# A change to a kernel

A Trainium2 kernel in raw Bass. Each change is traced through the code before it is run; then its result is given, and at the end why.

## The inputs

From the reference program:

~~~python
D_MODEL = 1024
BATCH = 1
SEQ = 256
DEPTH = 2
CHUNK = 64
N_META = 16
N_PAD = CHUNK - N_META
N_MIXERS = 2
RMS_EPS = 1e-6
L2_EPS = 1e-6
GDN_QK_HEADS = 8
GDN_V_HEADS = 16
GDN_HEAD_DIM = 128
GDN_CONV = 4
GDN_KEY_DIM = GDN_QK_HEADS * GDN_HEAD_DIM
GDN_VAL_DIM = GDN_V_HEADS * GDN_HEAD_DIM
GDN_QKV_DIM = 2 * GDN_KEY_DIM + GDN_VAL_DIM
GDN_IN = GDN_QKV_DIM + GDN_VAL_DIM + 2 * GDN_V_HEADS
ML_HEADS = 4
ML_QK_DIM = 128
ML_V_DIM = 256
ML_GATE_CAP = 15.0
ML_QK_TOT = ML_HEADS * ML_QK_DIM
ML_V_TOT = ML_HEADS * ML_V_DIM
ML_IN = 2 * ML_QK_TOT + 2 * ML_V_TOT + 2 * ML_HEADS
FFN_DIM = 2816
FFN_CONV = 3
N_GDN_LAYERS = (DEPTH + 1) // 2
N_ML_LAYERS = DEPTH // 2
DEPTH_2 = 1
MEM_LEN = 256
CHUNK_2 = 128
SG_GROUPS = 8
SG_GROUP_DIM = 64
SG_WIDTH = SG_GROUPS * SG_GROUP_DIM
MLA_HEADS = 8
MLA_NOPE = 64
MLA_ROPE = 32
MLA_V = 64
MLA_QK = MLA_NOPE + MLA_ROPE
MLA_Q_RANK = 384
MLA_KV_RANK = 256
MLA_WIDTH = MLA_HEADS * MLA_V
MEM_HEADS = 4
MEM_HEAD_DIM = 128
N_BRANCH = 3
def setup_inputs(seed=0):
    out = dict(first_inputs(seed))
    for name, value in second_inputs(seed + 1).items():
        if name != "x":
            out[name + "_2"] = value
    return out
def setup_inputs(seed=0):
    import zlib
    import numpy as np
    out = dict(_drawn_inputs(seed))
    spreads = {}
    factors = {'ffn_conv_b': 4.093,
     'ffn1_norm_2': 5.904,
     'mix_norm_2': 5.487,
     'b_gate_2': 8.0,
     'sg_ln_g_2': 22.352,
     'sg_ln_b_2': 47.763,
     'sg_b_2': 3.609,
     'mla_cq_norm_2': 8.0,
     'mla_ckv_norm_2': 8.0,
     'mla_q_norm_2': 8.0,
     'mla_k_norm_2': 8.0,
     'mem_norm_2': 8.0,
     'mem_q_norm_2': 8.0,
     'mem_k_norm_2': 8.0,
     'ffn2_norm_2': 6.057}
    for name, (base, spread) in spreads.items():
        noise = np.random.default_rng([zlib.crc32(name.encode()), seed]).standard_normal(out[name].shape)
        drawn = base * np.exp(spread * noise) if base else spread * noise
        out[name] = __import__('jax').numpy.asarray(drawn.astype(out[name].dtype))
    for name, factor in factors.items():
        out[name] = (out[name] * factor).astype(out[name].dtype)
    return out
~~~

## The kernel

This version passes the check below. Parts that the changes do not touch are left out, as marked.

~~~python
from contextlib import ExitStack
import numpy as np
import concourse.bass as bass
from concourse import mybir
F32 = mybir.dt.float32
F32R = mybir.dt.float32r
I32 = mybir.dt.int32
ALU = mybir.AluOpType
ACT = mybir.ActivationFunctionType
AX_X = mybir.AxisListType.X
P = 128
D = 1024
DB = D // P
SEQ = 256
META = 16
# ... lines 16 to 21 left out
MLA_H, NOPE, ROPE, QK = 8, 64, 32, 96
# ... lines 23 to 87 left out
CONST_COLS, PARAM_COLS = {}, {}
def columns(table, sizes):
    at = 0
# ... lines 91 to 107 left out
        self.pos, self.seen = {}, {}
# ... lines 109 to 114 left out
    def inc(self, ins, name, step=None):
        self.pos[name] = self.pos.get(name, 0) + 1
        if step is not None:
            key = (name, step)
            assert self.seen.get(key, self.pos[name]) == self.pos[name], key
            self.seen[key] = self.pos[name]
        self.seen[name] = max(self.seen.get(name, 0), self.pos[name])
        return ins.then_inc(self.sem(name), 1)
    def value(self, name, step, turn=0):
        per = self.counts.get(name, 1)
        at = per if step == "last" else self.counts.get((name, step), 1)
# ... lines 126 to 128 left out
    def at(self, name, step="last", turn=0):
        return self.sem(name), self.value(name, step, turn)
# ... lines 131 to 134 left out
def program(nc, x_t, meta_t, mem_t, positions, stream, consts, params, sg_w_t, sg_bias, out_t, counts):
    with ExitStack() as ctx:
# ... lines 137 to 141 left out
        S = Steps(make_sem, counts)
# ... lines 143 to 145 left out
        with nc.sbuf_tensor("w_spare", [P, 2 * SPLIT_SLOTS * SLOT], F32) as t:
            spare = t
# ... lines 148 to 159 left out
        ps = [ctx.enter_context(nc.psum_tensor(f"bank{i}", [P, 512], F32))[:, :] for i in range(8)]
# ... lines 161 to 163 left out
        def pm(name, col=0):
            at, _ = PARAM_COLS[name]
            return Pm[:, at + col:at + col + 1]
        def area(at, *shape, of=None):
            n = int(np.prod(shape))
            v = (work if of is None else of)[:, at:at + n]
            if len(shape) == 2:
                v = v.rearrange("p (a b) -> p a b", b=shape[1])
            if len(shape) == 3:
                v = v.rearrange("p (a b c) -> p a b c", b=shape[1], c=shape[2])
            return v
        ident, ones = cn("ident"), cn("ones")
# ... lines 176 to 179 left out
        x_in = [S.sem(f"x_in{half}") for half in range(2)]
# ... lines 181 to 190 left out
            def bank(self, m=0):
                return ps[(self.ph.product0 + self.at + m) % BANKS]
# ... lines 193 to 199 left out
        def split_slab(eng, which, s, ph=None, i=None):
# ... lines 201 to 204 left out
            if which == "hi":
# ... lines 206 to 208 left out
                eng.activation(w_hi[:, slot, 0:size], raw_w, ACT.Copy).then_inc(hi_done, 1)
            else:
                eng.wait_ge(hi_done, at(SLOTS, s + 1))
                eng.tensor_tensor(w_lo[:, slot, 0:size], raw_w, w_hi[:, slot, 0:size].bitcast(F32), ALU.subtract).then_inc(lo_done, 1)
# ... lines 213 to 217 left out
        def each_product(eng, name, size, body, table=None, turns=None, split=None, late=None, lag=0, between=None,
# ... lines 219 to 267 left out
            if turns >= 2:
                if table is not None:
                    eng.preload_act_table(table)
                with eng.Fori(0, turns) as i:
# ... lines 272 to 289 left out
        def stream_pe(pe, name, x, n, between=None, lead=0, after_block=None, after_lead=None):
# ... lines 291 to 342 left out
            if turns >= 2:
                with pe.Fori(0, turns) as i:
# ... lines 345 to 351 left out
        A_HI, A_LO = (area(A_AT + i * DB * A_STEP, DB, A_STEP, of=work_r) for i in range(2))
        A2_HI, A2_LO = (area(A2_AT + i * DB * SEQ, DB, SEQ, of=work_r) for i in range(2))
        STEPS = 8
        def split_act(act, use, src, hi, blocks, n, ready=None):
            S.begin("x_hi")
            per = blocks // STEPS
            for i in range(STEPS):
                if ready is not None:
                    ready(per * i + per - 1)
                k = slice(per * i, per * i + per)
                S.inc(act.activation(hi[:, k, 0:n], src[:, k, 0:n], ACT.Copy), "x_hi", i)
        def split_dve(dve, use, src, hi, lo, blocks, n):
            S.begin("x_lo")
            per = blocks // STEPS
            for i in range(STEPS):
                k = slice(per * i, per * i + per)
                dve.wait_ge(*S.at("x_hi", i, use))
                S.inc(dve.tensor_tensor(lo[:, k, 0:n], src[:, k, 0:n], hi[:, k, 0:n].bitcast(F32), ALU.subtract), "x_lo", i)
# ... lines 370 to 389 left out
        def norm_act(act, use, src, blocks, n, width, ready=None, kind="norm", table=True):
# ... lines 391 to 399 left out
            S.inc(act.activation(rms_of[kind][:, 1, 0:n], stat[kind][:, 0:n], ACT.Sqrt, bias=bias, scale=1.0 / width), f"{kind}_act", "rms")
# ... lines 401 to 458 left out
        def rown_act(act, use, squares, n, rows, scale, eps, table=True):
# ... lines 460 to 464 left out
            if use:
                act.wait_ge(*S.at("rown_dve", "rows", use - 1))
            S.inc(act.activation(rrow[0:rows, 1, 0:n], ps[5 if use == 3 else 4][0:rows, 0:n], ACT.Sqrt, bias=eps[0:rows, :], scale=scale), "rown_act", "root")
        def rown_dve(dve, use, n, rows):
            S.begin("rown_dve")
            dve.wait_ge(*S.at("rown_act", "root", use))
            S.inc(dve.reciprocal(rrow[0:rows, 0, 0:n], rrow[0:rows, 1, 0:n]), "rown_dve", "rows")
        def rown_pe(pe, use, sqr, blocks, per_row, n, rows):
# ... lines 473 to 477 left out
            for k in range(blocks):
                src = sqr(k)
                h = k // per_row
                mm = pe.matmul(ps[5 if use == 3 else 4][0:rows, 0:n], cn("row_of", 15 - h, rows)[0:src.shape[0], :], src,
# ... lines 482 to 499 left out
        par0 = 8704 + 8704
        mixw = mix[:, :, :].rearrange("p a b -> p (a b)")
        sqw = sq[:, :, :].rearrange("p a b -> p (a b)")
        names = ["vb", "nkbe", "ktl", "A0T", "attn", "X", "XT", "wT"]
        def tile4(v):
            return v.rearrange("p (a b) -> p a b", b=P)
        buf = {2: {n: area(par0 + 512 * i, 4, P) for i, n in enumerate(names)},
# ... lines 507 to 518 stand in the diff
        kn0, qn0 = (sqw[:, 1024 + 128 * i:1024 + 128 * (i + 1)].rearrange("p (a b) -> p a b", b=META) for i in range(2))
        obc = area(8704, HV, T)
        osq = area(8704 + 16 * T, HV, T)
        zs = sqw[:, 0:4 * T].rearrange("p (a b) -> p a b", b=T)
        hid_hi, hid_lo = (area(i * FB * T, FB, T, of=work_r) for i in range(2))
        hid1_hi, hid1_lo = (area(i * FB * SEQ, FB, SEQ, of=work_r) for i in range(2))
        f_at = 2 * FB * T
        raw = [area(f_at + i * 2 * (T + 2), 2, T + 2) for i in range(2)]
# ... lines 527 to 550 left out
        O_HI, O_LO = area(0, HV, T, of=work_r), area(8704 + 16 * T, HV, T, of=work_r)
        ML_HI, ML_LO = area(DB * T, DB, T, of=work_r), area(18108 + DB * T, DB, T, of=work_r)
# ... lines 553 to 562 left out
        def rows_log_act(act):
# ... lines 564 to 566 left out
            S.inc(act.activation(row[R_Y], row[R_Y], ACT.Exp, scale=-1.0), "rows_act")
# ... lines 568 to 570 left out
        def rows_sum_dve(dve):
# ... lines 572 to 581 left out
            for t0, c in TILES:
                S.inc(dve.tensor_scalar(row[R_EGL][:, t0:t0 + c], row[R_G][:, t0:t0 + c], row[R_G][:, t0 + c - 1:t0 + c], -1.0,
                                        ALU.subtract, ALU.mult), "rows_dve", "diff" if t0 == TILES[-1][0] else None)
# ... lines 585 to 588 left out
        def rows_last_dve(dve):
            dve.wait_ge(*S.at("rows_act", "exps"))
            S.inc(dve.scalar_tensor_tensor(out=row[R_NBEG], in0=row[R_BETA], scalar=-1.0, in1=row[R_EG], op0=ALU.mult, op1=ALU.mult),
                  "rows_dve", "rows")
        def rows_pe(pe):
            pe.wait_ge(*S.at("rows_dve", "rows"))
            for c, (t0, n) in enumerate(TILES):
                for q, r in enumerate((R_BETA, R_G, R_EGL, R_NBEG)):
                    mm = pe.transpose(PSB[0:n, (c * 4 + q) * HV:(c * 4 + q + 1) * HV], row[r][:, t0:t0 + n], ident[0:HV, 0:HV])
# ... lines 598 to 605 left out
        at, n = PARAM_COLS["gdn_conv"]
        gdn_taps = Pm[:, at:at + n].rearrange("p (b t) -> p b t", t=4)
        def qkv_act(act):
            def project(un):
# ... lines 610 to 612 left out
                act.activation(raw_c[:, un.j % 4, 3:T + 3], un.bank()[:, 0:T], ACT.Copy)
                un.free(act.activation(conv_y[:, un.j % 4, :], un.bank()[:, 0:T], ACT.Copy, scale=gdn_taps[:, un.u, 3:4]))
# ... lines 615 to 659 left out
        def qkv_pe(pe, slab):
            if slab == 7:
                rows_pe(pe)
            if slab == 4:
                pe.wait_ge(consts_in, 16)
            for k in (2 * slab - 8, 2 * slab - 7) if 4 <= slab < 12 else ():
                pe.wait_ge(S.sem("rown_squares"), k + 1)
                mm = pe.matmul(ps[4][0:16, 0:T], cn("row_of", 15 - k, 16), sqh[:, k, :], start=(k == 0), stop=(k == 15))
                if k == 15:
                    S.begin("rown_pe")
# ... lines 670 to 685 stand in the diff
        def two(v):
            return v.unsqueeze(2).broadcast_to([v.shape[0], v.shape[1], 2, v.shape[-1]])
        def by2(v):
            return v.rearrange("p (a b) n -> p a b n", b=2)
        def over(v, n):
            return v.unsqueeze(1).broadcast_to([v.shape[0], n, v.shape[-1]])
        def down(v, n):
            return v.unsqueeze(2).broadcast_to([v.shape[0], v.shape[1], n])
        def first_pool(pool):
            inc = lambda ins, step=None: S.inc(ins, "first_pool", step)
            pool.wait_ge(*S.at("rows_dve", "rows"))
# ... lines 697 to 700 left out
            pool.wait_ge(*S.at("rown_dve", "rows", 0))
# ... lines 702 to 708 left out
            for l in range(1, L0):
                if l == 1:
                    pool.wait_ge(*S.at("first_dve", "XT0"))
                else:
                    pool.wait_ge(*S.at("first_pe", f"Y{l - 1}"))
                inc(pool.tensor_tensor(c0["Am"], c0["A0T"], over(lvl[0:META, l, 0:META], HV), ALU.mult), f"Am{l}")
        def first_diff_dve(dve):
            dve.wait_ge(S.sem("first_rows_in"), 16)
            S.inc(dve.tensor_tensor(c0["dec"], bc0[0:META, 32:48, :], over(cn("causal")[0:META, 0:META], HV), ALU.add), "first_dve")
            S.own(dve, "first_dve")
            S.inc(dve.tensor_tensor(c0["dec"], c0["dec"], down(colv[0:META, 0, 1, :], META), ALU.subtract), "first_dve", "diff")
        def first_decay_dve(dve):
            dve.wait_ge(*S.at("first_act", "dec"))
            S.inc(dve.tensor_tensor(c0["decb"], c0["dec"], bc0[0:META, 16:32, :], ALU.mult), "first_dve", "decb")
# ... lines 723 to 728 left out
        def first_dve(dve):
# ... lines 730 to 733 left out
            kk, kq = (ps[6][0:META, 128 * i:128 * (i + 1)].rearrange("p (a b) -> p a b", b=META) for i in range(2))
            inc(dve.tensor_tensor(by2(c0["A0T"]), two(kk), by2(c0["decb"]), ALU.mult))
            own()
            inc(dve.tensor_tensor(c0["Y"], c0["A0T"], over(lvl[0:META, 0, 0:META], HV), ALU.mult))
            own()
            inc(dve.tensor_tensor(c0["XT"], over(ident[0:META, 0:META], HV), c0["Y"], ALU.subtract), "XT0")
            inc(dve.tensor_tensor(by2(c0["attn"]), two(kq), by2(c0["dec"]), ALU.mult), "attn")
            def values(half):
                dve.wait_ge(*S.at("first_pe", f"vtok{half}"))
                for b in (2 * half, 2 * half + 1):
                    inc(dve.tensor_tensor(vb0[0:META, 4 * b:4 * b + 4, :], tile4(ps[2 + b][0:META, :]),
                                          down(colv[0:META, 0, 0, 4 * b:4 * b + 4], P), ALU.mult), "vb" if b == 3 else None)
            for l in range(1, L0):
                if l < L0 - 1:
                    dve.wait_ge(*S.at("first_pe", f"XX{l}"))
                    inc(dve.tensor_tensor(c0["X"], c0["X"], ps[7][0:META, 256:512].rearrange("p (a b) -> p a b", b=META), ALU.subtract))
                dve.wait_ge(*S.at("first_pe", f"XXT{l}"))
                inc(dve.tensor_tensor(c0["XT"], c0["XT"], ps[6][0:META, 256:512].rearrange("p (a b) -> p a b", b=META), ALU.subtract), f"XT{l}")
                if l == 1:
                    for b in range(2):
                        kt = two(tile4(ps[b][0:META, :]))
                        inc(dve.tensor_tensor(by2(ktl0[0:META, 8 * b:8 * b + 8, :]), kt, by2(down(colv[0:META, 0, 2, 8 * b:8 * b + 8], P)), ALU.mult),
# ... lines 756 to 759 left out
            ahead_kn(dve, 0)
            ahead_diff(dve, 0)
            dve.wait_ge(*S.at("first_pe", "S"))
            for b in range(2):
                inc(dve.tensor_copy(St0[:, 4 * b:4 * b + 4, :], tile4(ps[b])), "S" if b else None)
        def first_decay_act(act):
            act.wait_ge(*S.at("first_dve", "diff"))
            S.inc(act.activation(c0["dec"], c0["dec"], ACT.Exp), "first_act", "dec")
# ... lines 768 to 774 stand in the diff
                act.wait_ge(*S.at("first_pe", f"Y{l}"))
                inc(act.activation(c0["Y"], ps[7][0:META, 0:256].rearrange("p (a b) -> p a b", b=META), ACT.Copy), f"Y{l}")
            act.wait_ge(*S.at("first_pe", "vn"))
            for b in range(4):
                inc(act.activation(vb0[0:META, 4 * b:4 * b + 4, :], tile4(ps[2 + b][0:META, :]), ACT.Copy), "vn" if b == 3 else None)
            ahead_exp(act, 0)
            act.wait_ge(*S.at("first_pe", "S"))
            for b in (2, 3):
                inc(act.activation(St0[:, 4 * b:4 * b + 4, :], tile4(ps[b]), ACT.Copy), "S" if b == 3 else None)
            act.wait_ge(*S.at("first_pe", "o"))
            inc(act.activation(qkv[:, 16:32, 0:META], ps[6][:, 0:256].rearrange("p (a b) -> p a b", b=META), ACT.Copy), "o")
        def first_pe(pe):
# ... lines 787 to 793 stand in the diff
                pe.matmul(small(6, 0, h), kn0[:, h, :], kn0[:, h, :], start=True, stop=True)
                mm = pe.matmul(small(6, 0, 8 + h), kn0[:, h, :], qn0[:, h, :], start=True, stop=True)
            inc(mm, "kq")
            def keys():
                pe.wait_ge(*S.at("qkv_act", turn=31 + CONV_AHEAD))
                for h in range(HQ):
                    mm = pe.transpose(ps[h // 4][0:META, h % 4 * P:(h % 4 + 1) * P], kn0[:, h, :], ident)
                inc(mm, "ktok")
            def values(half):
                for h in range(8 * half, 8 * half + 8):
                    mm = pe.transpose(ps[2 + h // 4][0:META, h % 4 * P:(h % 4 + 1) * P], qkv[:, 16 + h, 0:META], ident)
                inc(mm, f"vtok{half}")
            pe.wait_ge(*S.at("first_dve", "XT0"))
            for h in range(HV):
                mm = pe.transpose(small(7, 1, h), c0["XT"][:, h, :], ident[0:META, 0:META])
            inc(mm, "X")
            for l in range(1, L0):
                pe.wait_ge(*S.at("first_pool", f"Am{l}"))
                if l == 1:
                    pe.wait_ge(*S.at("first_act", "X"))
                pe.wait_ge(*S.at("first_dve", f"XT{l - 1}"))
                for h in range(HV):
                    mm = pe.matmul(small(7, 0, h), c0["Am"][:, h, :], c0["X"][:, h, :], start=True, stop=True)
                inc(mm, f"Y{l}")
                if l == 1:
                    keys()
                elif l == 2:
                    pe.wait_ge(*S.at("first_act", "masks"))
                    values(1)
                pe.wait_ge(*S.at("first_act", f"Y{l}"))
                if l < L0 - 1:
                    for h in range(HV):
                        mm = pe.matmul(small(7, 1, h), c0["XT"][:, h, :], c0["Y"][:, h, :], start=True, stop=True)
                    inc(mm, f"XX{l}")
                if l == 1:
                    pe.wait_ge(*S.at("first_dve", "attn"))
                for h in range(HV):
                    mm = pe.matmul(small(6, 1, h), c0["Y"][:, h, :], c0["XT"][:, h, :], start=True, stop=True)
# ... lines 832 to 834 left out
            pe.wait_ge(*S.at("first_dve", f"XT{L0 - 1}"))
            for h in range(HV):
                mm = pe.matmul(ps[2 + h // 4][0:META, h % 4 * P:(h % 4 + 1) * P], c0["XT"][:, h, :], vb0[0:META, h, :], start=True, stop=True)
# ... lines 838 to 842 left out
            for h in range(HV):
                mm = pe.matmul(ps[6][:, h * META:(h + 1) * META], vb0[0:META, h, :], c0["attn"][:, h, :], start=True, stop=True)
# ... lines 845 to 857 left out
        def ahead_diff(dve, t):
            for c in (1, 2):
                t0, n = TILES[c]
                S.inc(dve.tensor_tensor(buf[c]["dec"], bc[:, 8:12, t0:t0 + n], over(cn("causal")[:, 0:P], 4), ALU.add), "ahead_dve")
            for c in (1, 2):
                S.own(dve, "ahead_dve", t)
                g_col = colv[:, c, 1, :].rearrange("p (g h) -> p g h", h=4)[:, t, :]
                S.inc(dve.tensor_tensor(buf[c]["dec"], buf[c]["dec"], down(g_col, P), ALU.subtract), "ahead_dve", f"diff{c}")
        def ahead_v(act, t):
            S.begin("ahead_act")
            v = work[:, 16 * T:32 * T].rearrange("p (g h t) -> p g h t", h=4, t=T)[:, t, :, META:T]
            S.inc(act.activation(vs[:, :, META:T], v, ACT.Copy), "ahead_act", "v")
        def ahead_exp(act, t):
            for c in (1, 2):
                act.wait_ge(*S.at("ahead_dve", f"diff{c}", t))
                S.inc(act.activation(buf[c]["dec"], buf[c]["dec"], ACT.Exp), "ahead_act", f"dec{c}")
        def ahead_beta(pool, t):
            S.begin("ahead_pool")
            for c in (1, 2):
                t0, n = TILES[c]
# ... lines 878 to 889 stand in the diff
                pool.wait_ge(*S.at("scan_pool", "qd", g))
                fetch_gate_rows(pool, g + 1)
                fetch_norm_rows(pool, g + 1)
                ahead_beta(pool, g + 1)
        def group_dve(dve, g, last):
            inc = lambda ins, step=None: S.inc(ins, "scan_dve", step)
            own = lambda: S.own(dve, "scan_dve", g)
# ... lines 897 to 935 stand in the diff
                            attn(c)
# ... lines 937 to 946 stand in the diff
            dve.wait_ge(*S.at("scan_pe", "S", g))
            inc(dve.tensor_tensor(St2, St2, tile4(bank(1, 3)), ALU.add), "S")
        def group_act(act, g, last):
            inc = lambda ins, step=None: S.inc(ins, "scan_act", step)
            S.begin("scan_act")
# ... lines 952 to 972 stand in the diff
            for c in CHUNKS:
                t0, n = TILES[c]
                act.wait_ge(*S.at("scan_pe", f"vn{c}", g))
                inc(act.activation(buf[c]["X"], tile4(bank(c, 1)), ACT.Copy), f"vn{c}")
                if c == 1 and not last:
                    ahead_exp(act, g + 1)
                act.wait_ge(*S.at("scan_pe", f"o{c}", g))
                dst = work[:, 16 * T:32 * T].rearrange("p (g h t) -> p g h t", h=4, t=T)[:, g, :, t0:t0 + n]
                ins = act.activation(dst, tile4(bank(c, 2)), ACT.Copy)
                if c == 1:
                    inc(ins, "o1")
                else:
                    ins.then_inc(S.sem("group_out"), 1)
        def group_pe(pe, g):
            inc = lambda ins, step=None: S.inc(ins, "scan_pe", step)
            S.begin("scan_pe")
# ... lines 989 to 994 stand in the diff
                t0, n = TILES[c]
                for h in range(2):
                    mm = pe.matmul(bank(c, 0)[:, col(h)], kn[:, h, t0:t0 + n], kn[:, h, t0:t0 + n], start=True, stop=True)
                inc(mm, f"kk{c}")
            for c in CHUNKS:
                t0, n = TILES[c]
                for h in H4:
                    pe.transpose(bank(c, 1)[:, col(h)], vs[:, h, t0:t0 + n], ident)
                for h in range(2):
                    pe.matmul(bank(c, 3)[:, col(h)], kn[:, h, t0:t0 + n], qn[:, h, t0:t0 + n], start=True, stop=True)
                    pe.transpose(bank(c, 3)[:, col(2 + h)], kn[:, h, t0:t0 + n], ident)
# ... lines 1006 to 1045 stand in the diff
                for h in H4:
                    mm = pe.matmul(bank(c, 0)[:, col(h)], buf[c]["nkbe"][:, h, :], buf[c]["XT"][:, h, :], start=True, stop=True)
                inc(mm, f"wT{c}")
            for c in CHUNKS:
                B, state = buf[c], St if c == 1 else St2
                t0, n = TILES[c]
                pe.wait_ge(*S.at("scan_act", f"wT{c}", g))
                if c == 2:
                    pe.wait_ge(*S.at("scan_dve", "S", g))
                for h in H4:
                    pe.matmul(bank(c, 1)[:, col(h)], B["XT"][:, h, :], B["vb"][:, h, :], start=True, stop=False)
                    mm = pe.matmul(bank(c, 1)[:, col(h)], B["wT"][:, h, :], state[:, h, :], start=False, stop=True)
                inc(mm, f"vn{c}")
                pe.wait_ge(*S.at("scan_act", f"vn{c}", g))
                if c == 1:
                    for h in H4:
                        mm = pe.matmul(bank(c, 3)[:, col(h)], B["ktl"][:, h, :], B["X"][:, h, :], start=True, stop=True)
                    inc(mm, "S")
                pe.wait_ge(*S.at("scan_pool", "qd", g))
                for h in H4:
                    pe.matmul(bank(c, 2)[:, col(h)], state[:, h, :], qd[:, h, t0:t0 + n], start=True, stop=False)
                    mm = pe.matmul(bank(c, 2)[:, col(h)], B["X"][:, h, :], B["attn"][:, h, :], start=False, stop=True)
                inc(mm, f"o{c}")
        GROUPS = 4
# ... lines 1070 to 1097 stand in the diff
            eng.wait_ge(*S.at("scan_pool", turn=GROUPS - 1))
        def gate_pool(pool):
            pool.wait_ge(*S.at("rown_dve", "rows", 1))
            pool.dma_start(scr_o, rrow[:, 0, :]).then_inc(S.sem("o_rows_out"), 16)
            pool.wait_ge(S.sem("o_rows_out"), 16)
            pool.dma_start(obc, on_all(scr_o, 0, (T, HV), (1, T))).then_inc(S.sem("o_rows_in"), 16)
        def gate_act(act):
            def body(un):
# ... lines 1106 to 1108 left out
            def high(un):
# ... lines 1110 to 1112 left out
                ins = act.activation(O_HI[:, un.u, :], qkv[:, 16 + un.u, :], ACT.Copy)
# ... lines 1114 to 1116 left out
        def gate_dve(dve):
# ... lines 1118 to 1127 left out
            def low(pair):
                if pair == 0:
                    S.begin("x_lo")
                dve.wait_ge(*S.at("x_hi", pair, 2))
                k = slice(2 * pair, 2 * pair + 2)
                S.inc(dve.tensor_tensor(O_LO[:, k, :], qkv[:, 16 + 2 * pair:18 + 2 * pair, :], O_HI[:, k, :].bitcast(F32), ALU.subtract), "x_lo", pair)
# ... lines 1134 to 1136 left out
        def evac_mix_act(act, name, n):
            def body(un):
                un.ready(act)
                square(act, un.j, un.bank()[:, 0:n], n)
                un.free(act.activation(mix[:, un.j, 0:n], un.bank()[:, 0:n], ACT.Copy))
# ... lines 1142 to 1151 left out
        def conv_up_act(act, layer):
            taps, bias = ffn_params(layer)
            w = FED[layer]
            def project(un):
# ... lines 1156 to 1158 left out
                for m in range(2):
                    un.was_read(act, m)
                    S.inc(act.activation(y_gu[p2][:, m, 0:w], raw[p2][:, m, 2:w + 2], ACT.Identity, bias=bias[:, un.u, m:m + 1],
                                         scale=taps[:, un.u, m, 2:3]), "up_tap", m)
# ... lines 1163 to 1167 left out
            each_product(act, f"up{layer}", 2, project, ACT.Silu, split="hi", late=silu, lag=1,
                         tail=lambda: third_slab(act, "hi", f"down{layer}"))
# ... lines 1170 to 1192 left out
        def conv_up_pool(pool, layer):
            w, hi, lo = FED[layer], (hid_hi, hid1_hi)[layer], (hid_lo, hid1_lo)[layer]
            def body(un):
# ... lines 1196 to 1203 left out
                S.inc(pool.tensor_tensor(lo[:, un.u, :], h, hi[:, un.u, :].bitcast(F32), ALU.subtract), "up_pool")
            each_product(pool, f"up{layer}", 2, body)
        MG = Unit(PLAN["ml_gates"], 1, 0, 0, 0)
        def ml_rows_act(act):
            inc = lambda ins, step=None: S.inc(ins, "mlr_act", step)
            act.wait_ge(*S.at("mlr_dve", "raw"))
            inc(act.activation(mrow[M_Y], mrow[M_Y], ACT.Tanh, scale=1.0 / 15.0))
            inc(act.activation(mrow[M_LI], mrow[M_LI], ACT.Tanh, scale=1.0 / 15.0), "tanh")
# ... lines 1212 to 1214 left out
            inc(act.activation(mrow[M_E], mrow[M_E], ACT.Exp, scale=-15.0))
            S.own(act, "mlr_act")
            inc(act.activation(mrow[M_E], mrow[M_E], ACT.Ln, bias=1.0), "ln")
        def ml_floor_act(act):
            inc = lambda ins, step=None: S.inc(ins, "mlr_act", step)
            act.wait_ge(*S.at("mlr_dve", "m"))
            inc(act.activation(mrow[M_EM], mrow[M_T], ACT.Exp, scale=-1.0), "em")
# ... lines 1222 to 1232 left out
        def ml_decay_dve(dve):
# ... lines 1234 to 1239 left out
            inc(dve.tensor_tensor(mrow[M_C], mrow[M_T], mrow[M_E], ALU.subtract))
# ... lines 1241 to 1243 left out
            inc(dve.scalar_tensor_tensor(out=mrow[M_C], in0=mrow[M_LI], scalar=15.0, in1=mrow[M_B], op0=ALU.mult, op1=ALU.subtract), "c")
# ... lines 1245 to 1248 left out
        def ml_rows_pe(pe):
            pe.wait_ge(*S.at("mlr_dve", "c"))
            for c, (t0, n) in enumerate(TILES):
                mm = pe.transpose(PSB[0:n, c * ML_H:(c + 1) * ML_H], mrow[M_C][:, t0:t0 + n], ident[0:ML_H, 0:ML_H])
# ... lines 1253 to 1313 left out
        def ml_values_pe(pe, c):
# ... lines 1315 to 1317 left out
            for k in range(8):
                mm = pe.transpose(ps[4 + 2 * (c % 2) + k // 4][0:n, (k % 4) * P:(k % 4 + 1) * P], mlT[:, 8 + k, t0:t0 + n], ident)
                if k % 4 == 3:
                    S.inc(mm, "ml_pe", f"v{c}.{k // 4}")
        def ml_values_act(act, c):
            t0, n = TILES[c]
            for q in range(2):
                act.wait_ge(*S.at("ml_pe", f"v{c}.{q}"))
                S.inc(act.activation(v_tok[0:n, c, 4 * q:4 * q + 4, :], tile4(ps[4 + 2 * (c % 2) + q][0:n, :]), ACT.Copy), "ml_act", f"v{c}.{q}")
# ... lines 1327 to 1372 left out
        def ml_act(act):
# ... lines 1374 to 1376 left out
            def squares(h):
# ... lines 1378 to 1382 left out
                for m in range(2):
                    inc(act.activation(hT[:, 2 * h + m, :], ml_bank(h, 1 + m)[:, 0:T], ACT.Copy), f"raw{h}" if m else None)
                act.wait_ge(*S.at("ml_dve", f"den{h}"))
                inc(act.activation(den[h % 2][:, 1, :], den[h % 2][:, 0, :], ACT.Square, scale=DEN_SCALE), f"den_sq{h}")
            def root(h):
                act.wait_ge(*S.at("ml_pe", f"sums{h}"))
                inc(act.activation(mrms[:, h, :], ml_bank(h, 0)[:, 0:T], ACT.Sqrt, scale=1.0 / 256), f"root{h}")
            def high(h):
                for k in (2 * h, 2 * h + 1):
                    act.wait_ge(*S.at("mln_dve", k))
                    S.inc(act.activation(ML_HI[:, k, 0:MIXED[1]], hT[:, k, LIVE:T], ACT.Copy), "x_hi", k)
            S.begin("x_hi")
            for pair in ((0, 1), (2, 3)):
                for stage in (squares, root, high):
                    for h in pair:
# ... lines 1398 to 1404 left out
        def ml_dve(dve):
# ... lines 1406 to 1422 left out
            def scale(h):
# ... lines 1424 to 1430 left out
            def low(h):
                for k in (2 * h, 2 * h + 1):
                    dve.wait_ge(*S.at("x_hi", k, 5))
                    S.inc(dve.tensor_tensor(ML_LO[:, k, 0:MIXED[1]], hT[:, k, LIVE:T], ML_HI[:, k, 0:MIXED[1]].bitcast(F32), ALU.subtract), "x_lo", k)
# ... lines 1435 to 1439 left out
            scale(0)
            weights(2)
            scale(1)
# ... lines 1443 to 1448 left out
            scale(2)
            low(2)
            scale(3)
# ... lines 1452 to 1458 left out
        hid2_hi, hid2_lo = (area(keep_at + i * FB * SEQ, FB, SEQ, of=work_r) for i in range(2))
# ... lines 1460 to 1473 left out
        def mem_k_act(act, products):
            for j in products:
                un = Unit(PLAN["mem_k"], 1, j, 0, 0)
                un.ready(act)
                un.free(act.activation(kmem[:, j, :], un.bank()[:, 0:SEQ], ACT.Copy))
        def mem_v_act(act):
            for j in range(4):
                un = Unit(PLAN["mem_v"], 1, j, 0, 0)
                un.ready(act)
                un.free(act.activation(vmem[:, j % 2, j // 2 * SEQ:(j // 2 + 1) * SEQ], un.bank()[:, 0:SEQ], ACT.Copy))
# ... lines 1484 to 1598 left out
        def sg_pool(pool):
            pool.dma_start(Wsg, sg_w_t).then_inc(S.sem("sg_in"), 16)
            for half in range(2):
                pool.dma_start(sg_bt[64 * half:64 * half + 64, :, :],
                               bass.AP(sg_bias.tensor, half * P, [[0, 64], [2 * P, 4], [1, P]])).then_inc(S.sem("sg_in"), 16)
# ... lines 1604 to 1680 left out
        turned = [cqT[:, 0:2, :], ckvT]
# ... lines 1682 to 1762 left out
        def rope_turn_dve(dve, i):
            inc = lambda ins, step=None: S.inc(ins, "mla_dve", step)
            both = lambda v: v.unsqueeze(1).broadcast_to([QK, 2, SEQ])
# ... lines 1766 to 1781 left out
        def mla_pool(pool):
            pool.wait_ge(*S.at("rown_dve", "rows", 3))
# ... lines 1784 to 1797 left out
        def mem_rows_pool(pool):
            pool.wait_ge(*S.at("rown_dve", "rows", 2))
# ... lines 1800 to 1810 left out
        def scores_pe(pe, h):
            causal, rows, part, q, k, v, _ = head(h)
# ... lines 1813 to 1823 left out
        def turn_pe(pe, h):
            causal, rows, part, q, k, v, _ = head(h)
# ... lines 1826 to 1846 left out
        def softmax_dve(dve, h):
            causal, rows, part, q, k, v, _ = head(h)
            inc = lambda ins, step=None: S.inc(ins, "att_dve", step)
            own = lambda: S.own(dve, "att_dve")
            scale, end, st = rows ** -0.5, part[1][1], soft[:, h % 2]
# ... lines 1852 to 1868 left out
        def exp_act(act, h):
            causal, rows, part, q, k, v, _ = head(h)
            scale, st = rows ** -0.5, soft[:, h % 2]
# ... lines 1872 to 1977 left out
        def _(sp):
            sp.dma_start(hs[:, :, 0:META], meta_t.rearrange("(k p) t -> p k t", p=P)).then_inc(S.sem("meta_in"), 16)
            for half in range(2):
                rows = slice(half * D // 2, (half + 1) * D // 2)
                sp.dma_start(hs[:, half * DB // 2:(half + 1) * DB // 2, META:T],
                             x_t[rows, :].rearrange("(k p) t -> p k t", p=P)).then_inc(x_in[half], 16)
# ... lines 1984 to 1999 left out
        def _(pool):
# ... lines 2001 to 2022 left out
        def _(act):
# ... lines 2024 to 2123 left out
        def _(dve):
# ... lines 2125 to 2149 left out
            for half in range(2):
                dve.wait_ge(x_in[half], 16)
# ... lines 2152 to 2238 left out
        def _(pe):
# ... lines 2240 to 2262 left out
            pe.wait_ge(S.sem("group_out"), GROUPS + 1)
# ... lines 2264 to 2339 left out
        for at, src in places:
# ... lines 2341 to 2382 left out
def const_layout():
# ... lines 2384 to 2386 left out
        at, n = CONST_COLS[name]
# ... lines 2388 to 2401 left out
    half = ROPE // 2
# ... lines 2403 to 2422 left out
        at, n = PARAM_COLS[name]
# ... lines 2424 to 2462 left out
    for _ in range(2):
# ... lines 2464 to 2469 left out
~~~

## The check

Each version is built for the chip and then run in the instruction-level simulator with its race detector on. The run must end, and the outputs must be finite and agree with the reference within bounds. A version can fail by a data race, a semaphore race, a deadlock, NaN or inf, wrong values, a read of memory that it has not written, or a refusal by the build. The simulator fills memory that was never written with NaN and refuses most reads of bytes that still belong to an earlier tile.

## Change 1, to the kernel above

~~~diff
--- before.py
+++ after.py
@@ -507,12 +507,19 @@
                1: {n: tile4(mixw[:, 512 * i:512 * (i + 1)]) if i < 4 else tile4(sqw[:, 512 * (i - 4):512 * (i - 3)])
                    for i, n in enumerate(names)}}
         St0 = area(0, HV, P, of=spare)
-        low_masks = area(2048, 5, P // 2, of=spare)
+        in_half = area(2048, 7, 64, of=spare)
+        below, level0, ident64 = in_half[:, 0:5, :], in_half[:, 5, :], in_half[:, 6, :]
+        HALVES = (slice(0, 64), slice(64, P))
         bc0 = sqw[:, 0:64 * META].rearrange("p (a b) -> p a b", b=META)
         for i, n in enumerate(("Y", "decb", "dec")):
             for c in (1, 2):
                 buf[c][n] = area(3072 + 1024 * i + 512 * (c - 1), 4, P, of=spare)
-        Yc = {c: buf[c]["Y"].rearrange("p a b -> p (a b)")[:, 0:256].rearrange("p (a b) -> p a b", b=64) for c in (1, 2)}
+        def halves_of(name):
+            both = {c: buf[c][name].rearrange("p a b -> p (a b)").rearrange("p (i a b) -> p i a b", i=2, b=64) for c in (1, 2)}
+            return [{c: both[c][:, i] for c in (1, 2)} for i in range(2)]
+        A64, Aoff = halves_of("A0T")
+        Yc, XT64 = halves_of("Y")
+        X64, _ = halves_of("X")
         vb0, ktl0 = (area(par0 + 2048 * i, HV, P) for i in range(2))
         c0 = {n: mixw[0:META, 256 * i:256 * (i + 1)].rearrange("p (a b) -> p a b", b=META)
               for i, n in enumerate(("dec", "decb", "A0T", "attn", "X", "XT", "Am", "Y"))}
@@ -670,16 +677,6 @@
                     S.inc(mm, "rown_pe", "sums")
         L0, L1 = 4, 7
         TOP = L1 - 1
-        def even(v, l):
-            return v.rearrange("p (n two s) -> p n two s", two=2, s=1 << l)[:, :, 0, :]
-        def odd(v, l):
-            return v.rearrange("p (n two s) -> p n two s", two=2, s=1 << l)[:, :, 1, :]
-        def even4(v, l):
-            return v.rearrange("p h (n two s) -> p h n two s", two=2, s=1 << l)[:, :, :, 0, :]
-        def odd4(v, l):
-            return v.rearrange("p h (n two s) -> p h n two s", two=2, s=1 << l)[:, :, :, 1, :]
-        def blocks4(v, l):
-            return v.rearrange("p (h n s) -> p h n s", h=4, s=1 << l)
         lvl = cn("level").rearrange("p (l b) -> p l b", b=P)
         def bank(c, i):
             return ps[4 * (c % 2) + i]
@@ -768,7 +765,10 @@
         def first_act(act):
             inc = lambda ins, step=None: S.inc(ins, "first_act", step)
             act.wait_ge(*S.at("first_pe", "masks"))
-            inc(act.activation(low_masks, ps[5][:, 0:320].rearrange("p (a b) -> p a b", b=64), ACT.Copy), "masks")
+            inc(act.activation(below, ps[5][:, 0:320].rearrange("p (a b) -> p a b", b=64), ACT.Copy))
+            for s in HALVES:
+                inc(act.activation(level0[s, :], lvl[s, 0, s], ACT.Copy))
+                inc(act.activation(ident64[s, :], ident[s, s], ACT.Copy), "masks" if s.start else None)
             act.wait_ge(*S.at("first_pe", "X"))
             inc(act.activation(c0["X"], ps[7][0:META, 256:512].rearrange("p (a b) -> p a b", b=META), ACT.Copy), "X")
             for l in range(1, L0):
@@ -787,7 +787,8 @@
             inc = lambda ins, step=None: S.inc(ins, "first_pe", step)
             small = lambda b, half, h: ps[b][0:META, 256 * half + h * META:256 * half + (h + 1) * META]
             for l in range(1, TOP):
-                mm = pe.matmul(ps[5][:, (l - 1) * 64:l * 64], lvl[:, l, :], even(ident, l), start=True, stop=True)
+                for s in HALVES:
+                    mm = pe.matmul(ps[5][s, (l - 1) * 64:l * 64], lvl[s, l, s], ident[s, s], start=True, stop=True)
             inc(mm, "masks")
             pe.wait_ge(*S.at("first_dve", "kn"))
             for h in range(HQ):
@@ -878,12 +879,15 @@
                 pool.wait_ge(*S.at("ahead_act", f"dec{c}", t))
                 S.inc(pool.tensor_tensor(buf[c]["decb"], buf[c]["dec"], bc[:, 4:8, t0:t0 + n], ALU.mult), "ahead_pool", f"decb{c}")
         CHUNKS = (1, 2)
-        half = lambda v, i: tile4(v)[:, 2 * i:2 * i + 2, :]
+        LOW, HIGH = HALVES
+        pair = lambda v, i: tile4(v)[:, 2 * i:2 * i + 2, :]
         packed = lambda v: v[:, 0:4 * 64].rearrange("p (h n) -> p h n", n=64)
         def group_pool(pool, g, last):
             inc = lambda ins, step=None: S.inc(ins, "scan_pool", step)
             S.begin("scan_pool")
             pool.wait_ge(*S.at("scan_pe", "kk2", g))
+            for c in CHUNKS:
+                inc(pool.memset(buf[c]["XT"][:, :, LOW], 0.0), f"zero{c}")
             inc(pool.tensor_tensor(by2(qd[:, :, META:T]), two(qn[:, :, META:T]), by2(bc[:, 12:16, META:T]), ALU.mult), "qd")
             if not last:
                 pool.wait_ge(*S.at("scan_dve", "decayed", g))
@@ -897,39 +901,36 @@
             S.begin("scan_dve")
             cv = colv[:, :, :, :].rearrange("p c q (g h) -> p c q g h", h=4)
             cb = colb[:, :, :].rearrange("p c (g h) -> p c g h", h=4)
+            def decayed_keys(c, out, rows, cols):
+                kk = pair(bank(c, 0), 0)[rows, :, cols]
+                return dve.tensor_tensor(by2(out), two(kk), by2(buf[c]["decb"][rows, :, cols]), ALU.mult)
             for c in CHUNKS:
-                B = buf[c]
                 dve.wait_ge(*S.at("scan_pe", f"kk{c}", g))
                 dve.wait_ge(*S.at("ahead_pool", f"decb{c}", g))
-                inc(dve.tensor_tensor(by2(B["A0T"]), two(half(bank(c, 0), 0)), by2(B["decb"]), ALU.mult), f"A0T{c}")
+                for s in HALVES:
+                    inc(decayed_keys(c, A64[c][s], s, s))
                 own()
-                inc(dve.tensor_tensor(B["Y"], B["A0T"], over(lvl[:, 0, :], 4), ALU.mult))
+                inc(dve.tensor_tensor(Yc[c], A64[c], over(level0, 4), ALU.mult))
                 own()
-                inc(dve.tensor_tensor(B["XT"], over(ident, 4), B["Y"], ALU.subtract), f"XT{c}.0")
+                inc(dve.tensor_tensor(XT64[c], over(ident64, 4), Yc[c], ALU.subtract), f"XT{c}.0")
+                inc(decayed_keys(c, Aoff[c][LOW], LOW, HIGH), f"off{c}")
             def attn(c):
                 B = buf[c]
-                inc(dve.tensor_tensor(by2(B["attn"]), two(half(bank(c, 3), 0)), by2(B["dec"]), ALU.mult))
+                inc(dve.tensor_tensor(by2(B["attn"]), two(pair(bank(c, 3), 0)), by2(B["dec"]), ALU.mult))
             def keys(c, name, scale):
-                inc(dve.tensor_tensor(by2(buf[c][name]), two(half(bank(c, 3), 1)), by2(down(scale, P)), ALU.mult), f"{name}{c}")
-            def below(c, l):
-                dve.wait_ge(*S.at("scan_pe", f"Y{c}.{l}", g))
-                inc(dve.tensor_tensor(Yc[c], packed(bank(c, 0)), over(low_masks[:, l - 1, :], 4), ALU.mult), f"Y{c}.{l}")
-            def update(c, l):
-                B = buf[c]
-                dve.wait_ge(*S.at("scan_pe", f"XX{c}.{l}", g))
-                inc(dve.tensor_tensor(even4(B["X"], l), even4(B["X"], l), blocks4(bank(c, 2)[:, 0:256], l), ALU.subtract), f"X{c}.{l}")
+                inc(dve.tensor_tensor(by2(buf[c][name]), two(pair(bank(c, 3), 1)), by2(down(scale, P)), ALU.mult), f"{name}{c}")
             for l in range(1, TOP):
                 for c in CHUNKS:
-                    if l == 1:
-                        dve.wait_ge(*S.at("scan_act", f"X{c}", g))
-                    below(c, l)
+                    dve.wait_ge(*S.at("scan_pe", f"Y{c}.{l}", g))
+                    inc(dve.tensor_tensor(Yc[c], packed(bank(c, 0)), over(below[:, l - 1, :], 4), ALU.mult), f"Y{c}.{l}")
                 if l == 1:
                     inc(dve.tensor_copy(St, St0[:, :, :].rearrange("p (g h) n -> p g h n", h=4)[:, g, :, :]))
                     own()
                     last_token = TILES[1][0] + P - 1
                     inc(dve.tensor_tensor(St2, St, bc[:, 12:16, last_token:last_token + 1].broadcast_to([P, 4, P]), ALU.mult), "decayed")
                 for c in CHUNKS:
-                    update(c, l)
+                    dve.wait_ge(*S.at("scan_pe", f"XX{c}.{l}", g))
+                    inc(dve.tensor_tensor(X64[c], X64[c], packed(bank(c, 2)), ALU.subtract), f"X{c}.{l}")
                 if l in (2, 3, 4):
                     for c in CHUNKS:
                         if l == 2:
@@ -937,10 +938,11 @@
                         else:
                             keys(c, *(("nkbe", cb[:, c, g, :]) if l == 3 else ("ktl", cv[:, c, 2, g, :])))
             for c in CHUNKS:
-                B = buf[c]
+                dve.wait_ge(*S.at("scan_pe", f"Y{c}.{TOP}", g))
+                inc(dve.tensor_copy(Yc[c][HIGH], packed(bank(c, 0))[HIGH]), f"Y{c}.{TOP}")
+            for c in CHUNKS:
                 dve.wait_ge(*S.at("scan_pe", f"XX{c}.{TOP}", g))
-                dve.wait_ge(*S.at("scan_act", f"XT{c}.{TOP - 1}", g))
-                inc(dve.tensor_tensor(B["XT"][0:64, :, 64:P], B["XT"][0:64, :, 64:P], packed(bank(c, 2))[0:64], ALU.subtract), f"XT{c}.{TOP}")
+                inc(dve.tensor_scalar(buf[c]["XT"][LOW, :, HIGH], packed(bank(c, 2))[LOW], -1.0, None, ALU.mult), f"XT{c}.{TOP}")
             if not last:
                 ahead_kn(dve, g + 1)
                 ahead_diff(dve, g + 1)
@@ -952,21 +954,23 @@
             cv = colv[:, :, :, :].rearrange("p c q (g h) -> p c q g h", h=4)
             for c in CHUNKS:
                 act.wait_ge(*S.at("scan_pe", f"X{c}", g))
-                inc(act.activation(buf[c]["X"], tile4(bank(c, 2)), ACT.Copy), f"X{c}")
+                inc(act.activation(X64[c], packed(bank(c, 2)), ACT.Copy), f"X{c}")
             for l in range(1, TOP):
-                for c in CHUNKS:
-                    act.wait_ge(*S.at("scan_pe", f"XT{c}.{l}", g))
-                    inc(act.activation(odd4(buf[c]["XT"], l), blocks4(bank(c, 2)[:, 256:512], l), ACT.Copy), f"XT{c}.{l}")
                 if l == 1:
                     for c in CHUNKS:
                         for h in range(4):
                             ins = act.activation(buf[c]["vb"][:, h, :], bank(c, 1)[:, h * P:(h + 1) * P], ACT.Copy, scale=cv[:, c, 0, g, h:h + 1])
                         inc(ins, f"vb{c}")
+                for c in CHUNKS:
+                    act.wait_ge(*S.at("scan_pe", f"XT{c}.{l}", g))
+                    if l < TOP - 1:
+                        inc(act.activation(XT64[c], packed(bank(c, 1)), ACT.Copy), f"XT{c}.{l}")
+                    else:
+                        act.wait_ge(*S.at("scan_pool", "zero2", g))
+                        for s in HALVES:
+                            inc(act.activation(buf[c]["XT"][s, :, s], packed(bank(c, 1))[s], ACT.Copy), f"XT{c}.{l}" if s.start else None)
                 if l == 3 and not last:
                     ahead_v(act, g + 1)
-            for c in CHUNKS:
-                act.wait_ge(*S.at("scan_pe", f"Y{c}.{TOP}", g))
-                inc(act.activation(Yc[c], packed(bank(c, 0)), ACT.Copy), f"Y{c}.{TOP}")
             for c in CHUNKS:
                 act.wait_ge(*S.at("scan_pe", f"wT{c}", g))
                 inc(act.activation(buf[c]["wT"], tile4(bank(c, 0)), ACT.Copy), f"wT{c}")
@@ -989,6 +993,12 @@
             H4 = range(4)
             col = lambda h: slice(h * P, (h + 1) * P)
             side = lambda h: slice(h * 64, (h + 1) * 64)
+            def by_halves(out, left, right):
+                for h in H4:
+                    for s in HALVES:
+                        mm = pe.matmul(out[s, side(h)], left[s, h, :], right[s, h, :], start=True, stop=True)
+                return mm
+            id4 = ident64.unsqueeze(1).broadcast_to([P, 4, 64])
             pe.wait_ge(*S.at("ahead_dve", "kn", g))
             pe.wait_ge(*S.at("ahead_act", "v", g))
             for c in CHUNKS:
@@ -1006,40 +1016,38 @@
             pe.wait_ge(S.sem("group_out"), g + 1)
             for c in CHUNKS:
                 pe.wait_ge(*S.at("scan_dve", f"XT{c}.0", g))
-                for h in H4:
-                    mm = pe.transpose(bank(c, 2)[:, col(h)], buf[c]["XT"][:, h, :], ident)
-                inc(mm, f"X{c}")
-            def below(c, l):
-                B = buf[c]
+                inc(by_halves(bank(c, 2), XT64[c], id4), f"X{c}")
+            def by_x(c, l):
                 pe.wait_ge(*(S.at("scan_act", f"X{c}", g) if l == 1 else S.at("scan_dve", f"X{c}.{l - 1}", g)))
-                for h in H4:
-                    mm = pe.matmul(bank(c, 0)[:, side(h)], B["A0T"][:, h, :], even(B["X"][:, h, :], l), start=True, stop=True)
-                inc(mm, f"Y{c}.{l}")
+                pe.wait_ge(*S.at("scan_dve", f"off{c}", g))
+                inc(by_halves(bank(c, 0), A64[c], X64[c]), f"Y{c}.{l}")
             def turned(c, l):
-                for h in H4:
-                    mm = pe.matmul(bank(c, 2)[:, 256 + 64 * h:256 + 64 * (h + 1)], buf[c]["X"][:, h, :], odd(ident, l), start=True, stop=True)
-                inc(mm, f"XT{c}.{l}")
+                if l == 1:
+                    pe.wait_ge(*S.at("scan_act", f"vb{c}", g))
+                inc(by_halves(bank(c, 1), X64[c], id4), f"XT{c}.{l}")
             def product(c, l):
-                B = buf[c]
                 pe.wait_ge(*S.at("scan_dve", f"Y{c}.{l}", g))
                 if l > 1:
                     pe.wait_ge(*S.at("scan_act", f"XT{c}.{l - 1}", g))
-                for h in H4:
-                    mm = pe.matmul(bank(c, 2)[:, side(h)], B["XT"][:, h, :], Yc[c][:, h, :], start=True, stop=True)
-                inc(mm, f"XX{c}.{l}")
-            for l in range(1, L1):
+                inc(by_halves(bank(c, 2), XT64[c], Yc[c]), f"XX{c}.{l}")
+            for l in range(1, TOP):
                 for c in CHUNKS:
-                    below(c, l)
+                    by_x(c, l)
                     if l > 1:
                         turned(c, l - 1)
-                for c in CHUNKS if l < TOP else ():
+                for c in CHUNKS:
                     product(c, l)
             for c in CHUNKS:
-                B = buf[c]
+                pe.wait_ge(*S.at("scan_dve", f"X{c}.{TOP - 1}", g))
+                turned(c, TOP - 1)
+                for h in H4:
+                    mm = pe.matmul(bank(c, 0)[HIGH, side(h)], Aoff[c][LOW, h, :], X64[c][LOW, h, :], start=True, stop=True)
+                inc(mm, f"Y{c}.{TOP}")
+            for c in CHUNKS:
                 pe.wait_ge(*S.at("scan_act", f"XT{c}.{TOP - 1}", g))
-                pe.wait_ge(*S.at("scan_act", f"Y{c}.{TOP}", g))
+                pe.wait_ge(*S.at("scan_dve", f"Y{c}.{TOP}", g))
                 for h in H4:
-                    mm = pe.matmul(bank(c, 2)[0:64, side(h)], Yc[c][:, h, :], B["XT"][:, h, 64:P], start=True, stop=True)
+                    mm = pe.matmul(bank(c, 2)[LOW, side(h)], Yc[c][HIGH, h, :], buf[c]["XT"][HIGH, h, HIGH], start=True, stop=True)
                 inc(mm, f"XX{c}.{TOP}")
             for c in CHUNKS:
                 pe.wait_ge(*S.at("scan_dve", f"XT{c}.{TOP}", g))
@@ -1070,28 +1078,24 @@
         def scan_pool(pool):
             first_pool(pool)
             ahead_beta(pool, 0)
-            with pool.Fori(0, GROUPS - 1) as g:
-                group_pool(pool, g, False)
-            group_pool(pool, GROUPS - 1, True)
+            for g in range(GROUPS):
+                group_pool(pool, g, g == GROUPS - 1)
         def scan_dve(dve):
             first_dve(dve)
-            with dve.Fori(0, GROUPS - 1) as g:
-                group_dve(dve, g, False)
-            group_dve(dve, GROUPS - 1, True)
+            for g in range(GROUPS):
+                group_dve(dve, g, g == GROUPS - 1)
         def scan_act(act):
             act.preload_act_table(ACT.Exp)
             ahead_v(act, 0)
             first_act(act)
-            with act.Fori(0, GROUPS - 1) as g:
-                group_act(act, g, False)
-            group_act(act, GROUPS - 1, True)
+            for g in range(GROUPS):
+                group_act(act, g, g == GROUPS - 1)
         def scan_pe(pe):
             first_pe(pe)
             pe.wait_ge(*S.at("first_dve", "S"))
             pe.wait_ge(*S.at("first_act", "o"))
-            with pe.Fori(0, GROUPS - 1) as g:
+            for g in range(GROUPS):
                 group_pe(pe, g)
-            group_pe(pe, GROUPS - 1)
         def scan_done(eng):
             eng.wait_ge(S.sem("group_out"), GROUPS + 1)
             eng.wait_ge(*S.at("scan_dve", "S", GROUPS - 1))
~~~

### Trace

1. The diff, hunk by hunk.
- Hunk 1: `low_masks` (320 columns of `spare` at 2048) becomes `in_half` (448 columns) holding `below`, `level0`, `ident64`. `halves_of` cuts `A0T`, `Y`, `X` into two [128,4,64] views: `A64`/`Aoff`, `Yc`/`XT64`, `X64`.
- Hunk 2: the even/odd view helpers go.
- Hunk 3: `first_act` adds four copies; "masks" moves to the last.
- Hunk 4: mask matmuls into `ps[5]` are split by partition half.
- Hunk 5: `group_pool` adds two memsets of `XT[:, :, LOW]`, steps "zero1", "zero2".
- Hunks 6, 7: `group_dve` works on 64-wide halves, adds "off{c}", takes over the `Y{c}.6` copy, writes `XT[LOW, :, HIGH]` by `tensor_scalar`.
- Hunk 8: `group_act` moves "vb" ahead; XT copies read `bank(c, 1)`.
- Hunks 9, 10: `by_halves` issues, per head, a LOW and a HIGH matmul; `turned` writes `bank(c, 1)`.
- Hunk 11: the `Fori` loops become Python loops over 4 groups.

2. Space. `in_half` covers 2048..2495; `buf[1]["Y"]` starts at 3072. No overlap. `St0` ends at 2047. Each `buf` tile has 512 columns: `Yc` takes 0..255 of `Y`, `XT64` 256..511, so they are disjoint.

3. Counts under unrolling. `inc` asserts `self.seen.get(key, pos) == pos`. Each group calls `S.begin`, and the passing code already traces `group_*` twice (loop body, last group), with `ahead_*` steps before the steps that follow. In `group_act`, "vb" and the XT steps sit at the same positions for every g. `value` multiplies by `turn` in lines 126 to 128, which are left out. `first_act` now increments 5 times before "masks" is reached; waits go by step name.

4. Operands. VectorE: `decayed_keys` has one PSUM input (`kk`) and one SBUF input (`decb`), both on `rows`, output `A64[c][s]` on the same rows. `Yc = A64 * level0` has two SBUF inputs, both starting at partition 0. The memset is on SBUF, legal for GpSimd. Matmuls: `left[s]`, `right[s]` start at partition 0 or 64 with K = 64, M = 64, output at 0 or 64: tile positions (0,0) and (64,64). At the top level `Aoff[LOW]`, `X64[LOW]` into `bank[HIGH]` is (0,64), and `Yc[HIGH]`, `XT[HIGH]` into `bank[LOW]` is (64,0). All lie on 0/32/64/96.

5. Do two row tiles meet in one bank? The Trainium skill, PSUM, states that writes from different row tiles of one tiling mode into one bank × quadrant collide, and quotes the vendor that row tiles cannot use the same bank together; TensorE: Matmul & The Clock Gate states that matmuls on different row groups run concurrently. In `by_halves(bank(c, 2), ...)`, h = 0: LOW writes partitions 0..63, columns 0..63; HIGH writes partitions 64..127, columns 0..63, same bank, no wait between. h = 3: columns 192..255, the same pattern. Row tile 0 only touches quadrants 0,1 and row tile 64 only quadrants 2,3, so the measured bank × quadrant condition is not met; the vendor's broader wording (same bank) is met. The same holds for the masks in `ps[5]`, l = 1..5. This stays an open risk, met first in `first_pe`.

6. Neighbours across tile positions. Top level, c = 1 (banks 4..7): `turned(1, 5)` writes bank 5, then row tile 0 writes bank 4 [HIGH], quadrants 2,3. The earlier row-tile-64 write of those quadrants is `by_x(1, 5)`, whose "Y1.5" VectorE awaited before "X1.5", which TensorE awaits. Closed. Next, row tile 64 writes bank 6 [LOW]; the last writer was `product(1, 5)`, complete behind "XX1.5" then "X1.5". Then `wT` writes bank 4 with all 128 rows after waiting "XT{c}.6". On entry: `by_halves(bank(c, 2), XT64, id4)` follows the full-row matmuls into `bank(c, 3)`, another bank, after the waits on `group_out` and "XT{c}.0".

7. `bank(c, 0)` readers of kk. `by_x(c, 1)` overwrites columns 0..255; the last reader is "off{c}", and `pe.wait_ge(... f"off{c}")` closes it. Does VectorE's "off" read of bank 0 overlap another engine there? ScalarE reads `bank(c, 2)` at that time; its `wT` read belongs to the previous group and precedes the `vn` matmuls.

8. `bank(c, 1)`. It holds the transposed `vs`; ScalarE reads it for "vb". `turned(c, 1)` waits "vb{c}". Does "vb" follow the transposes? ScalarE waited "X1", "X2", matmuls issued after those transposes, and matmuls complete in program order. `turned(c, l)` for l ≥ 2 overwrites what ScalarE copied at "XT{c}.{l-1}": `turned(c, 2)` runs in trip l = 3, after `product(c, 2)` waited "XT{c}.1". `turned(c, 5)` follows `product(c, 5)`, which waited "XT{c}.4". The `vn` matmuls follow the wait on "XT{c}.5".

9. `XT64`. Written by VectorE ("XT{c}.0"), read by the transpose and `product(c, 1)`, rewritten by ScalarE after "XT{c}.1", issued after `product(c, 1)`. Trip l = 3: "XT{c}.2" follows `product(c, 2)`. Next group: VectorE writes after "kk{c}", which follows all earlier matmuls. `X64`: ScalarE writes ("X{c}"); VectorE's first update waits "XX{c}.1", behind `by_x(c, 1)` which waited "X{c}", so the removed wait is covered. The update at l = 2 waits "XX{c}.2", issued after `turned(c, 1)` read `X64`. `X64` overlays `X`, whose last readers are the previous group's "S"/"o" matmuls.

10. Full `XT`, every block written? LOW×LOW: memset, then ScalarE behind "zero2"; GpSimd's steps count in order, so "zero2" includes "zero1". HIGH×LOW: memset, 0. HIGH×HIGH: ScalarE. LOW×HIGH: VectorE "XT{c}.6". The memset waits "kk2", after the previous `vn` reads. For g = 0, `buf[2]["XT"]` (par0+3072..3583) overlays `ktl0` (par0+2048..4095), read by `first_pe`'s state matmuls, which precede "kk2". `buf[1]["XT"]` is `sqw` 1024..1535, over `kn0`, `qn0`, whose TensorE reads precede as well; `bc0` ends at 1023.

11. `level0`, `ident64`: written before "masks"; `first_pe` waits "masks" at l = 2, so "kk{c}" is behind it, and so is VectorE's first read.

12. Values. `by_x` gives A64ᵀ·X64, masked by `below` = lvlᵀ restricted to each half; XX = X·Y; X −= XX. With X block-diagonal at level l, mask∘(A·X) equals (mask∘A)·X. Top: Y[HIGH] = A21·X11; XX[LOW] = Yᵀ·X22ᵀ = (X22·A21·X11)ᵀ; negated into `XT[LOW, :, HIGH]`, the right block. The removed wait on "XT{c}.5" is held by TensorE before "XX{c}.6".

13. Cycles. ScalarE: X, vb, XT1..XT5; "vb" needs only "X{c}". `ahead_v` after XT3 and `ahead_kn` prepare the next group; `ahead_v` has no wait, and `ahead_kn` waits for GpSimd's row fetches, which need only "kk2", "decayed" and "qd". "zero2" needs only "kk2". No cycle appears.

14. Weighing. Every cross-engine access closes on a printed wait, and the algebra matches. The riskiest new access is the pair of unsynchronised matmuls from row tiles 0 and 64 into one bank, first `pe.matmul(ps[5][s, ...], lvl[s, l, s], ident[s, s])`; it is closed only by the output's partition slice `s` (in `by_halves`, `out[s, side(h)]`) keeping each row tile in its own quadrants. If the check treats the bank whole, a bank conflict comes first. The forecast is a pass, with that conflict as the main alternative.

Verdict before the run: it passes the check (chance of passing: 62 in 100).

### Result

The version passed the check. It also gave the right result on a Trainium2 chip.

## Why change 1 passed

A near version failed with a data race:

~~~text
RaceCondition: Serialization hazard (Pool instruction with Q7 core 4 writing SBUF partitions 64-79 then Pool instruction with Q7 core 0 writing SBUF partitions 64-79): the earlier instruction is Pool instruction #19 and engine Pool is only synchronized with Pool instructions through #17 when the current instruction issues; two Q7 cores both reading, or both writing, the same 16 SBUF partitions at the same time can corrupt data and hang the Pool engine (seen on trn2 hardware). Make the Pool engine wait for the earlier instruction's completion before it issues the current one.
Earlier instruction:
[cut]
~~~

From that version to this one:

~~~diff
--- before.py
+++ after.py
@@ -888,5 +888,5 @@
             pool.wait_ge(*S.at("scan_pe", "kk2", g))
             for c in CHUNKS:
-                inc(pool.memset(buf[c]["XT"][HIGH, :, LOW], 0.0), f"zero{c}")
+                inc(pool.memset(buf[c]["XT"][:, :, LOW], 0.0), f"zero{c}")
             inc(pool.tensor_tensor(by2(qd[:, :, META:T]), two(qn[:, :, META:T]), by2(bc[:, 12:16, META:T]), ALU.mult), "qd")
             if not last:
@@ -1079,26 +1079,22 @@
             first_pool(pool)
             ahead_beta(pool, 0)
-            with pool.Fori(0, GROUPS - 1) as g:
-                group_pool(pool, g, False)
-            group_pool(pool, GROUPS - 1, True)
+            for g in range(GROUPS):
+                group_pool(pool, g, g == GROUPS - 1)
         def scan_dve(dve):
             first_dve(dve)
-            with dve.Fori(0, GROUPS - 1) as g:
-                group_dve(dve, g, False)
-            group_dve(dve, GROUPS - 1, True)
+            for g in range(GROUPS):
+                group_dve(dve, g, g == GROUPS - 1)
         def scan_act(act):
             act.preload_act_table(ACT.Exp)
             ahead_v(act, 0)
             first_act(act)
-            with act.Fori(0, GROUPS - 1) as g:
-                group_act(act, g, False)
-            group_act(act, GROUPS - 1, True)
+            for g in range(GROUPS):
+                group_act(act, g, g == GROUPS - 1)
         def scan_pe(pe):
             first_pe(pe)
             pe.wait_ge(*S.at("first_dve", "S"))
             pe.wait_ge(*S.at("first_act", "o"))
-            with pe.Fori(0, GROUPS - 1) as g:
+            for g in range(GROUPS):
                 group_pe(pe, g)
-            group_pe(pe, GROUPS - 1)
         def scan_done(eng):
             eng.wait_ge(S.sem("group_out"), GROUPS + 1)
~~~

The weakest place is the new GpSimd memset in `group_pool`, which runs among Pool instructions on all 128 partitions: `ahead_beta`'s `decb` writes before it and the `qd` write after it.

The message gives the rule: two Q7 cores writing the same 16 SBUF partitions at once can corrupt data and hang the Pool engine. The Trainium skill, GPSIMD Engine Reference, adds that consecutive Pool instructions are no barrier between cores.

In a Pool compute instruction the cores are counted from the operand's start partition. The near version's `memset(buf[c]["XT"][HIGH, :, LOW], 0.0)` starts at 64, so core 0 writes 64-79. The earlier instruction #19 had core 4 there, so it started at 0, likely a `decb` write. The only wait printed between them, on TensorE's "kk2", left Pool synchronized through #17 only.

`pool.memset(buf[c]["XT"][:, :, LOW], 0.0)` starts at 0, so core 4 serves 64-79 in the memsets and in both neighbours, one after another.

The wider memset also covers LOW×LOW, which ScalarE writes later; `act.wait_ge(*S.at("scan_pool", "zero2", g))` orders the two.

The paired half matmuls stay in separate quadrants through `out[s, side(h)]`. The chip run gave the right result with them.

The trace in hindsight. The reasons were incomplete: no step checked which Q7 cores the memsets use against their Pool neighbours. Step 4 stopped at "legal for GpSimd"; step 10 closed the memsets only against other engines: ScalarE through "zero2" and TensorE's earlier reads through "kk2". Steps 6 to 10 and 12 carried the forecast.

Step 3 is false: "increments 5 times before "masks" is reached"; four increments precede it, and "masks" is the fifth.

The doubt of steps 5 and 14 is settled for the check: row tiles 0 and 64 in separate quadrants of one bank raised no conflict. The chip run was also right.

Step 3 rested on the left-out body of `value`, step 10 on the left-out state matmuls reading `ktl0`.

To carry over. When a change adds a GpSimd compute instruction, compare its start partition with those of the Pool instructions that may still be in flight around it.
